# A change to a kernel

A Trainium2 kernel in Tile for eight cores. Each change is traced through the code before it is run; then its result is given, and at the end why.

## The inputs

From the reference program:

~~~python
D_MODEL = 1024
BATCH = 1
SEQ = 512
DEPTH = 2
DA_HEADS = 4
DA_QK_DIM = 64
DA_V_DIM = 2 * DA_QK_DIM
DA_WIDTH = DA_HEADS * DA_V_DIM
Q_BLOCK = 128
HG_HEADS = 4
HG_K = 128
HG_V = 128
HG_KW = HG_HEADS * HG_K
HG_WIDTH = HG_HEADS * HG_V
HG_CHUNK = 64
SG_GROUPS = 8
SG_CHUNK = 128
SG_WIDTH = D_MODEL
SG_GROUP_DIM = SG_WIDTH // SG_GROUPS
REL_BUCKETS = 32
REL_MAX_DIST = 128
D_FF = -(-8 * D_MODEL // (3 * 256)) * 256
N_EVEN = (DEPTH + 1) // 2
N_ODD = DEPTH // 2
EVEN_SPLITS = (DA_WIDTH, DA_WIDTH, DA_WIDTH, HG_KW, HG_KW, HG_KW, HG_WIDTH, HG_WIDTH)
EVEN_IN = sum(EVEN_SPLITS)
ODD_IN = 2 * SG_WIDTH
EPS = 1e-6
kernel_name = 'hybrid_diffattn_hgrn2_sgu_encoder'
_drawn_inputs = setup_float32
def setup_float32(seed: int = 0) -> dict:
    key = jax.random.key(0)
    ks = jax.random.split(key, 22)
    def nrm(k, shape, scale):
        return jax.random.normal(k, shape, jnp.float32) * scale
    return {
        'x': nrm(ks[0], (BATCH, SEQ, D_MODEL), 1.0),
        'rel_bias': nrm(ks[1], (REL_BUCKETS, DA_HEADS), 0.5),
        'norm_mix': 1.0 + nrm(ks[2], (DEPTH, D_MODEL), 0.02),
        'norm_ffn': 1.0 + nrm(ks[3], (DEPTH, D_MODEL), 0.02),
        'norm_final': 1.0 + nrm(ks[4], (D_MODEL,), 0.02),
        'w_in_even': nrm(ks[5], (N_EVEN, D_MODEL, EVEN_IN), D_MODEL ** -0.5),
        'w_out_even': nrm(ks[6], (N_EVEN, DA_WIDTH + HG_WIDTH, D_MODEL), (DA_WIDTH + HG_WIDTH) ** -0.5),
        'lambda_q1': nrm(ks[7], (N_EVEN, DA_QK_DIM), 0.1),
        'lambda_k1': nrm(ks[8], (N_EVEN, DA_QK_DIM), 0.1),
        'lambda_q2': nrm(ks[9], (N_EVEN, DA_QK_DIM), 0.1),
        'lambda_k2': nrm(ks[10], (N_EVEN, DA_QK_DIM), 0.1),
        'da_subln': 1.0 + nrm(ks[11], (N_EVEN, DA_V_DIM), 0.02),
        'hg_lb_fwd': nrm(ks[12], (N_EVEN, HG_KW), 0.1),
        'hg_lb_bwd': nrm(ks[13], (N_EVEN, HG_KW), 0.1),
        'hg_norm': 1.0 + nrm(ks[14], (N_EVEN, HG_V), 0.02),
        'w_in_odd': nrm(ks[15], (N_ODD, D_MODEL, ODD_IN), D_MODEL ** -0.5),
        'sg_norm': 1.0 + nrm(ks[16], (N_ODD, SG_WIDTH), 0.02),
        'sg_w': nrm(ks[17], (N_ODD, SG_GROUPS, SG_CHUNK, SG_CHUNK), SG_CHUNK ** -0.5),
        'sg_b': 1.0 + nrm(ks[18], (N_ODD, SG_GROUPS, SG_CHUNK), 0.1),
        'w_out_odd': nrm(ks[19], (N_ODD, SG_WIDTH, D_MODEL), SG_WIDTH ** -0.5),
        'w_ffn_in': nrm(ks[20], (DEPTH, D_MODEL, 2 * D_FF), D_MODEL ** -0.5),
        'w_ffn_out': nrm(ks[21], (DEPTH, D_FF, D_MODEL), D_FF ** -0.5),
    }
def setup_float32(seed=0):
    import zlib
    import numpy as np
    out = dict(_drawn_inputs(seed))
    spreads = {}
    factors = {'norm_ffn': 3.325,
     'norm_final': 23.544,
     'lambda_q2': 6.661,
     'lambda_k2': 8.0,
     'da_subln': 4.415,
     'hg_norm': 6.483,
     'sg_norm': 106.75,
     'lambda_q1': 64.0,
     'lambda_k1': 64.0,
     'sg_b': 21.487}
    for name, (base, spread) in spreads.items():
        noise = np.random.default_rng([zlib.crc32(name.encode()), seed]).standard_normal(out[name].shape)
        drawn = base * np.exp(spread * noise) if base else spread * noise
        out[name] = __import__('jax').numpy.asarray(drawn.astype(out[name].dtype))
    for name, factor in factors.items():
        out[name] = (out[name] * factor).astype(out[name].dtype)
    return out
def setup_inputs():
    return {k: jnp.asarray(v).astype(jnp.bfloat16) for k, v in setup_float32(0).items()}
~~~

## The kernel

This version passes the check below. Parts that the changes do not touch are left out, as marked.

~~~python
import contextlib
import numpy as np
import ml_dtypes
import concourse.bass as bass
from concourse import mybir
ALL = ("core_a", "core_b", "hbm")
BF = mybir.dt.bfloat16
F32 = mybir.dt.float32
ACT = mybir.ActivationFunctionType
OP = mybir.AluOpType
AX = mybir.AxisListType
G = [list(range(8))]
EPS = 1e-6
LEVELS = [64, 32, 16, 8, 4, 2, 1]
NL = 9 * 128
def input_shard_spec():
    return {
        "rel_bias": (None, ("core_a", "core_b")),
        "sg_w": (None, ALL, None, None),
        "sg_b": (None, ALL, None),
        "sg_norm": (None, ALL),
    }
def _bucket(rel):
    n = abs(rel)
    base = 16 if rel > 0 else 0
    if n < 8:
        return base + n
    for i, t in enumerate((12, 16, 23, 32, 46, 64, 91)):
        if n < t:
            return base + 8 + i
    return base + 15
def _scan_matrices():
    M = np.zeros((128, NL), np.float32)
    for li, B in enumerate(LEVELS):
        for t in range(128):
            mid = (t // (2 * B)) * 2 * B + B
            if t >= mid:
                M[mid:t + 1, li * 128 + t] = 1
            else:
                M[t + 1:mid, li * 128 + t] = 1
    for t in range(128):
# ... lines 42 to 44 left out
def _block_masks():
    m = np.zeros((128, 5, 32), np.float32)
    for li, B in enumerate((8, 4, 2, 1)):
        for j in range(128):
            for i in range(32):
                jj = j % 32
                if jj // (2 * B) == i // (2 * B) and (jj // B) % 2 == 0 and (i // B) % 2 == 1:
                    m[j, li, i] = 1
    for j in range(128):
        m[j, 4, j % 32] = 1
    return m
CW = NL + 160 + 768
SW = 128 + 128 + 64
def _constants():
    M = _scan_matrices()
# ... lines 60 to 62 left out
    K = _block_masks()
    Kr = K[::-1, :, ::-1]
    cb = np.zeros((8, 128, CW), np.float32)
    for c in range(8):
        cb[c, :, 0:NL] = M if c % 2 == 0 else Mr
        cb[c, :, NL:NL + 160] = (K if c % 2 == 0 else Kr).reshape(128, 160)
        for li, B in enumerate((64, 32, 16)):
            first = ((np.arange(128) // B) % 2 == 0).astype(np.float32)
            kf = first if c % 2 == 0 else 1 - first
            o = NL + 160 + li * 128
            cb[c, :, o:o + 128] = kf
# ... lines 74 to 90 left out
    for c in range(2):
        for d in range(5):
            for m in range(255):
                blk = 128 * (d - 1) * (1 if c % 2 == 0 else -1)
                oh[_bucket(blk + m - 127), c * 1280 + d * 256 + m] = 1
    bf = ml_dtypes.bfloat16
    return cb.astype(bf), cs.astype(bf), cf, oh.astype(bf)
def kernel(tc, ins, outs):
    nc = tc.nc
    PE, DVE, AC, POOL, SP = nc.tensor, nc.vector, nc.scalar, nc.gpsimd, nc.sync
    out = outs[0][0]
    cb_d, cs_d, cf_d, oh_d = (nc.inline_tensor(a, name=n) for a, n in zip(_constants(), ("k_cb", "k_cs", "k_cf", "k_oh")))
    pid = SP.partition_id()
    par = pid % 2
    head = pid // 2
    x = ins["x"][0]
    with contextlib.ExitStack() as st:
        sb = st.enter_context(tc.sbuf_pool(name="sb", bufs=1))
        wk = st.enter_context(tc.sbuf_pool(name="wk", bufs=2))
        bg = st.enter_context(tc.sbuf_pool(name="bg", bufs=8))
        pools = [tc.psum_pool(name="ps", bufs=5), tc.psum_pool(name="pp", bufs=3)]
        pools = [(p, p.__enter__()) for p in pools]
        ps, psd = pools[0][1], pools[1][1]
        def bank(name, dt=F32):
            return ps.tile([128, 512 if dt == F32 else 1024], dt, name=name, tag="ps")
        def bank2(name, dt=F32):
            return psd.tile([128, 512 if dt == F32 else 1024], dt, name=name, tag="pd")
        tc.keep_in_program_order(AC.preload_act_table_set("natural_log_exp_and_others"))
        cs = sb.tile([128, SW], BF, name="cs")
        AC.dma_start(out=cs[:], in_=cs_d[:, :])
        nrow0 = sb.tile([8, 128], BF, name="nrow0")
        POOL.dma_start(out=nrow0[:], in_=ins["norm_mix"][0].rearrange("(k p) -> k p", p=128))
        nrow = sb.tile([35, 128], BF, name="nrow")
        POOL.dma_start(out=nrow[0:16, :], in_=ins["norm_mix"][:, :].rearrange("l (k p) -> (l k) p", p=128))
        oh = sb.tile([32, 1280], BF, name="oh")
        rb = sb.tile([32, 1], BF, name="rb")
        POOL.dma_start(out=rb[:], in_=ins["rel_bias"][:, :])
        POOL.dma_start(out=nrow[16:32, :], in_=ins["norm_ffn"][:, :].rearrange("l (k p) -> (l k) p", p=128))
        POOL.dma_start(out=nrow[32:33, :], in_=ins["hg_norm"][:, :])
        POOL.dma_start(out=nrow[33:34, :], in_=ins["da_subln"][:, :])
        POOL.dma_start(out=nrow[34:35, :], in_=ins["sg_norm"][:, :])
        lamt = sb.tile([128, 4, 64], BF, name="lamt")
        for i, n in enumerate(("lambda_q1", "lambda_k1", "lambda_q2", "lambda_k2")):
            POOL.dma_start(out=lamt[:, i, :], in_=ins[n][0].partition_broadcast(128))
        xt = []
        xr = x.rearrange("(b p) d -> b p d", p=128)
        for a in range(4):
            t = [par * 3, par + 1, 2 - par, 3 - par * 3][a]
            xa = bg.tile([128, 1024], BF, name=f"x{a}", tag="ev")
            SP.dma_start(out=xa[:], in_=xr[bass.ds(t, 1)].squeeze(0))
            xt.append(xa[:])
        W = ins["w_in_even"][0].rearrange("(k p) n -> p k n", p=128)
        win = sb.tile([128, 8, 896], BF, name="win", tag="win")
        wtok, wch = win[:, :, 0:384], win[:, :, 384:896]
        def load_w(dst, off):
            SP.dma_start(out=dst, in_=W[:, :, bass.ds(off, 128)])
        cb = sb.tile([128, CW], BF, name="cb")
        cf = sb.tile([128, 258], F32, name="cf")
        load_w(wtok[:, :, 0:128], 2048 + par * 512 + head * 128)
        load_w(wch[:, :, 0:128], 1536 + head * 128)
        SP.dma_start(out=cb[:], in_=cb_d[bass.ds(pid, 1)].squeeze(0))
        load_w(wtok[:, :, 128:256], 3072 + head * 128)
        SP.dma_start(out=oh[:], in_=oh_d[:, bass.ds(par * 1280, 1280)])
        SP.dma_start(out=cf[:], in_=cf_d[bass.ds(pid, 1)].squeeze(0))
        load_w(wch[:, :, 128:256], 512 + head * 128)
        load_w(wch[:, :, 256:384], 0 + head * 128)
        load_w(wtok[:, :, 256:384], 1024 + head * 128)
        load_w(wch[:, :, 384:512], 3584 + head * 128)
        wfi = [None, None]
        def load_wfi(l, gate=None, part=(0, 2)):
            if wfi[l] is None:
                wfi[l] = sb.tile([128, 8, 704], BF, name=f"wfi{l}", tag=("wfi", "win")[l])
            w = wfi[l]
            Wf = ins["w_ffn_in"][l].rearrange("(k p) n -> p k n", p=128)
            for h in range(*part):
                if gate is not None:
                    tc.keep_in_program_order(POOL.tensor_copy(w[0:1, 0, 352 * h:352 * h + 1], gate))
                SP.dma_start(out=w[:, :, 352 * h:352 * h + 352], in_=Wf[:, :, bass.ds(pid * 352 + 2816 * h, 352)])
        wfo = [[None] * 3, [None] * 3]
        def load_wfo(l, c, gate=None, part=(0, 4)):
            m = 96 if c == 2 else 128
            if wfo[l][c] is None:
                wfo[l][c] = sb.tile([128, 8, 1024], BF, name=f"wfo{l}{c}", tag=f"wfo{c}")
            w = wfo[l][c]
            Wo = ins["w_ffn_out"][l].rearrange("(r f) n -> f r n", r=8)
            for q in range(*part):
                if gate is not None:
                    tc.keep_in_program_order(POOL.tensor_copy(w[0:1, 2 * q, 0:1], gate))
                SP.dma_start(out=w[0:m, 2 * q:2 * q + 2], in_=Wo[c * 128:c * 128 + m, 2 * q:2 * q + 2])
        MT = cb[:, 0:NL]
        masks = cb[:, NL:NL + 160].rearrange("p (l i) -> p l i", i=32)
        I, J = cs[:, 0:128], cs[:, 128:256]
# ... lines 183 to 187 left out
        nhalf = sb.tile([128, 64], F32, name="nhalf")
        DVE.memset(nhalf[:], -0.5)
        neg1 = sb.tile([128, 1], F32, name="neg1")
        DVE.memset(neg1[:], -1.0)
        ones128 = sb.tile([128, 128], BF, name="ones128")
        DVE.memset(ones128[:], 1.0)
        onesb = ones128[:, 0:1]
        one1 = sb.tile([1, 128], BF, name="one1")
        DVE.memset(one1[:], 1.0)
        def warm(n, r=1):
            w = bank("warm")
            rhs = ones128[:].unsqueeze(1).broadcast_to([128, r, 128])
            for i in range(n):
                tc.keep_in_program_order(PE.matmul(w[:, 0:128 * r].rearrange("p (r t) -> p r t", r=r), lhsT=ones128[:], rhs=rhs, start=True, stop=True))
        def rstd_of(ms, name, eps=True):
            w = ms.shape[-1]
            r = sb.tile([ms.shape[0], w], F32, name=name)
            if eps:
                POOL.tensor_scalar(r[:], ms, EPS, None, OP.add)
                ms = r[:]
            POOL.tensor_tensor(r[:], ms, nhalf[0:ms.shape[0], 0:w], OP.pow)
            return r
        epst = sb.tile([128, 1], F32, name="epst")
        DVE.memset(epst[:], EPS)
        def rstd_act(ms, out_, tmp):
            AC.activation(tmp, ms, ACT.Ln, bias=epst[0:ms.shape[0]])
            AC.activation(out_, tmp, ACT.Exp, scale=-0.5)
        def sig(dst, src, n, name, tag=None):
            e = wk.tile([128, n], BF, name=name + "e", tag="sge")
            AC.activation(e[:], src, ACT.Exp, scale=-1.0)
            DVE.tensor_scalar(e[:], e[:], 2.0 ** 63, None, OP.min)
            l = wk.tile([128, n], F32, name=name + "l", tag="sgl")
            AC.activation(l[:], e[:], ACT.Ln, bias=1.0)
            AC.activation(dst, l[:], ACT.Exp, scale=-1.0)
        warm(50)
        gT0 = sb.tile([128, 8], F32, name="gT0")
# ... lines 224 to 226 left out
        hnT = sb.tile([128, 8, 512], BF, name="hnT", tag="hn")
        ssx = sb.tile([128, 4], F32, name="ssx")
        for a in range(4):
            junk = wk.tile([128, 1024], BF, name="junk", tag="junk")
            if a % 2 == 0:
                AC.activation(junk[:], xt[a], ACT.Square, scale=1.0 / 32, accum_out=ssx[:, a:a + 1])
            else:
                DVE.scalar_tensor_tensor(junk[:], xt[a], 1.0 / 1024, xt[a], OP.mult, OP.mult, accum_out=ssx[:, a:a + 1])
            r = sb.tile([128, 2], F32, name=f"rx{a}")
            rstd_act(ssx[:, a:a + 1], r[:, 0:1], r[:, 1:2])
            dr = wk.tile([128, 128], BF, name="dr", tag="vn")
            AC.activation(dr[:], I, ACT.Copy, scale=r[:, 0:1])
            T = slice(a * 128, (a + 1) * 128)
            for h in range(2):
# ... lines 241 to 243 left out
                if h == 0:
                    DVE.tensor_tensor(hnT[:, 0:4, T], tp[:].rearrange("p (k t) -> p k t", k=4), gT0[:, 0:4].unsqueeze(2).broadcast_to([128, 4, 128]), OP.mult)
                else:
                    DVE.tensor_tensor(hnT[:, 4:6, T], tp[:, 0:256].rearrange("p (k t) -> p k t", k=2), gT0[:, 4:6].unsqueeze(2).broadcast_to([128, 2, 128]), OP.mult)
                    for k in range(2, 4):
                        AC.activation(hnT[:, 4 + k, T], tp[:, k * 128:(k + 1) * 128], ACT.Copy, scale=gT0[:, 4 + k:5 + k])
        kk = sb.tile([128, 4, 128], BF, name="kk")
        itok = sb.tile([128, 4, 128], BF, name="itok", tag="s6")
        vtok = sb.tile([128, 4, 128], BF, name="vtok", tag="s7")
        payA = sb.tile([128, 8, 4, 16], BF, name="payA")
        payB = sb.tile([128, 8, 4, 16], BF, name="payB")
# ... lines 255 to 259 left out
        def chan(lo, n, name):
            p = bank(name)
            for k in range(8):
                PE.matmul(p[:, 0:n], lhsT=wch[:, k, lo:lo + 128], rhs=hnT[:, k, 0:n], start=k == 0, stop=k == 7)
            return p
        def tok(lo, tiles, name):
            p = bank(name)
            for a in range(tiles):
                for k in range(8):
                    PE.matmul(p[:, a * 128:(a + 1) * 128], lhsT=hnT[:, k, a * 128:(a + 1) * 128], rhs=wtok[:, k, lo:lo + 128], start=k == 0, stop=k == 7)
            return p
        pq = chan(0, 512, "pq")
        ez = sb.tile([128, 512], BF, name="ez")
        lT = sb.tile([128, 4, 128], BF, name="lT", tag="s5")
        for u in range(2):
            U = slice(256 * u, 256 * u + 256)
# ... lines 276 to 278 left out
        gT = sb.tile([128, 35], F32, name="gT")
# ... lines 280 to 284 left out
        subc = sb.tile([128, 1], F32, name="subc")
        DVE.tensor_scalar(subc[:], gT[:, 33:34], 0.8, None, OP.mult)
        bd = nc.dram_tensor("bd_scr", [1408], BF)
        brow = sb.tile([1, 1408], BF, name="brow", tag="wfo2")
        POOL.memset(brow[:, 1280:1408], 0.0)
        for lo, hi in ((0, 512), (512, 1024), (1024, 1280)):
            pb = bank("pb")
            PE.matmul(pb[0:1, 0:hi - lo], lhsT=rb[:], rhs=oh[:, lo:hi], start=True, stop=True)
            DVE.tensor_copy(brow[:, lo:hi], pb[0:1, 0:hi - lo])
        SP.dma_start(out=bd[:], in_=brow[0])
        hank = sb.tile([128, 5, 128], BF, name="hank")
        bap = bd[:]
        hank_src = bass.AP(bap.tensor, bap.offset, [[1, 128], [256, 5], [1, 128]])
        SP.dma_start(out=hank[:], in_=hank_src)
        xown = sb.tile([128, 512], BF, name="xown")
        xo = x.rearrange("(b r p) (h f) -> r h b p f", b=4, p=16, h=2)
        for h in range(2):
            SP.dma_start(out=xown[64 * h:64 * h + 64, :], in_=xo[bass.ds(pid, 1)].squeeze(0)[h])
        woe = sb.tile([128, 8, 1024], BF, name="woe", tag="wo")
        for q in range(2):
            SP.dma_start(out=woe[:, 4 * q:4 * q + 4], in_=ins["w_out_even"][0].rearrange("(k p) n -> p k n", p=128)[:, 4 * q:4 * q + 4])
        load_wfi(0)
        wuv = sb.tile([128, 8, 256], BF, name="wuv")
        Wd = ins["w_in_odd"][0].rearrange("(k p) n -> p k n", p=128)
        load_wfo(0, 0)
        r4 = lambda t: t[:].rearrange("p (a i) -> p a i", a=4)
        qT = sb.tile([128, 512], BF, name="qT", tag="s0")
        dk = sb.tile([128, 512], BF, name="dk", tag="s1")
        dq = sb.tile([128, 256], BF, name="dq")
        E = sb.tile([128, 9, 4, 128], BF, name="E", tag="wfo1")
        def decays(c):
            for a in range(4):
                pd = bank2("pd")
                PE.matmul(pd[:, 0:384], lhsT=lT[:, a, :], rhs=MT[:, c * 384:(c + 1) * 384], start=True, stop=True)
                AC.activation(E[:, 3 * c:3 * c + 3, a, :], pd[:, 0:384].rearrange("p (l i) -> p l i", l=3), ACT.Exp, scale=-1.0)
        lz = wk.tile([128, 512], F32, name="lz", tag="sgl")
        AC.activation(lz[:], ez[:], ACT.Ln, bias=1.0)
        fz = wk.tile([128, 512], BF, name="fz", tag="sge")
# ... lines 323 to 325 left out
        kT = sb.tile([128, 512], BF, name="kT", tag="s2")
# ... lines 327 to 331 left out
        sq = wk.tile([128, 512], BF, name="sq", tag="act")
# ... lines 333 to 342 left out
        km = sb.tile([128, 3, 512], BF, name="km")
        qm = sb.tile([128, 3, 512], BF, name="qm")
        for m_, t_, h_ in ((km, kT, half_k), (qm, qT, half_q)):
            for l in (2, 0, 1):
                (POOL if l == 2 else DVE).tensor_tensor(m_[:, l].rearrange("p (a i) -> p a i", a=4), r4(t_), h_[:, l, :].unsqueeze(1).broadcast_to([128, 4, 128]), OP.mult)
        Kx = sb.tile([128, 8, 512], BF, name="Kx", tag="wfo2")
        Qx = sb.tile([128, 8, 512], BF, name="Qx")
# ... lines 350 to 355 left out
        DVE.tensor_tensor(Kx[:, 6], Ef[:, 6], kT[:], OP.mult)
        POOL.tensor_tensor(Kx[:, 7], Ef[:, 8], kT[:], OP.mult)
        DVE.tensor_tensor(Qx[:, 6], Ef[:, 6], qT[:], OP.mult)
        POOL.tensor_tensor(Qx[:, 7], Ef[:, 7], qT[:], OP.mult)
        xk = lambda l, a: Kx[:, l, a * 128:(a + 1) * 128]
        xq = lambda l, a: Qx[:, l, a * 128:(a + 1) * 128]
        T32 = sb.tile([128, 4], F32, name="T32")
        DVE.tensor_scalar(T32[:], E[:, 7, :, 127], m0, None, OP.mult)
        DVE.scalar_tensor_tensor(T32[:], E[:, 7, :, 0], m1, T32[:], OP.mult, OP.add)
        QX = sb.tile([128, 3, 128], BF, name="QX")
# ... lines 366 to 368 left out
        attT = sb.tile([128, 4, 128], BF, name="attT")
# ... lines 370 to 379 left out
        for qa in range(2):
            es, rs = [], []
            ess.append((es, rs))
            for s in range(2):
                pss = bank("pss")
                P = slice(64 * s, 64 * s + 64)
                PE.matmul(pss[:], lhsT=dq[P, qa * 128:(qa + 1) * 128], rhs=dk[P, :], start=True, stop=False)
                PE.matmul(pss[:], lhsT=J, rhs=hank[:, 1 - qa:5 - qa, :], start=False, stop=True)
                nm = sb.tile([128, 1], F32, name=f"nm{qa}{s}")
                DVE.tensor_reduce(nm[:], pss[:], AX.X, OP.max, negate=True)
                e = wk.tile([128, 512], BF, name=f"e{s}", tag=("hi", "lo")[s])
                sm = sb.tile([128, 1], F32, name=f"sm{qa}{s}")
                AC.activation(e[:], pss[:], ACT.Exp, bias=nm[:], accum_out=sm[:])
                r = sb.tile([128, 1], F32, name=f"r{qa}{s}")
# ... lines 394 to 396 left out
        attc = sb.tile([128, 6, 128], BF, name="attc")
        PAIRS = [(0, 1), (0, 2), (0, 3), (1, 2), (1, 3), (2, 3)]
        rhsq = {(0, 1): xq(7, 1), (0, 2): QX[:, 0, :], (0, 3): QX[:, 1, :], (1, 2): xq(7, 2), (1, 3): QX[:, 2, :], (2, 3): xq(7, 3)}
        msk = sb.tile([128, 5, 4, 32], BF, name="msk")
        for l0, l1 in ((4, 5), (0, 4)):
# ... lines 402 to 404 left out
            for lv in range(l0, l1):
                for a in range(4):
                    for q in range(4):
                        s1 = slice(a * 128 + 32 * q, a * 128 + 32 * q + 32)
                        s2 = slice(32 * q, 32 * q + 32)
                        L, R = (kT[:, s1], qT[:, s1]) if lv == 4 else (Kx[:, 3 + lv, s1], Qx[:, 3 + lv, s1])
# ... lines 411 to 421 left out
        sg = wk.tile([128, 256], BF, name="sg", tag="xc")
# ... lines 423 to 425 left out
        le = sb.tile([128, 2, 64], F32, name="le")
        POOL.tensor_tensor(le[:, 0], lamt[:, 0], lamt[:, 1], OP.mult)
        POOL.tensor_tensor(le[:, 1], lamt[:, 2], lamt[:, 3], OP.mult)
        ls = sb.tile([128, 2], F32, name="ls")
        DVE.tensor_reduce(ls[:], le[:], AX.X, OP.add)
        lx = sb.tile([128, 2], F32, name="lx")
        AC.activation(lx[:], ls[:], ACT.Exp)
        nlam = sb.tile([128, 1], F32, name="nlam")
        DVE.scalar_tensor_tensor(nlam[:], lx[:, 1:2], -0.2, lx[:, 0:1], OP.add, OP.subtract)
        pTs = []
        for qa in range(2):
            es, rs = ess[qa]
            c2 = sb.tile([128, 1], F32, name=f"c2{qa}")
            DVE.tensor_tensor(c2[:], rs[1][:], nlam[:], OP.mult)
            dg = wk.tile([128, 2, 128], BF, name="dg", tag="vn")
# ... lines 441 to 446 left out
            pT = wk.tile([128, 4, 128], BF, name="pT", tag="pT")
            pTs.append(pT)
            for h in range(2):
                H = slice(2 * h, 2 * h + 2)
                src = tp[:].rearrange("p (k q) -> p k q", k=4)[:, H]
                if h == 0:
                    DVE.tensor_copy(pT[:, H], src)
                else:
                    AC.activation(pT[:, H], src, ACT.Copy)
        pa4 = pat[:].rearrange("p (a i) -> p a i", a=4)
# ... lines 457 to 479 left out
        gA = sb.tile([128, 8, 4, 16], BF, name="gA")
        gB = sb.tile([128, 8, 4, 16], BF, name="gB")
        fl = lambda t: t[:].rearrange("p R b t -> p R (b t)")
        with tc.collective(replica_groups=G, shared_outs=[gA[:], gB[:]], sems=2) as cc:
            ra, rb_ = cc.sems
            i1 = cc.remote_dma_broadcast_einops(fl(gB), fl(payB), remote_sem=rb_, rearrange="R p S f -> S p R f")
            i2 = cc.remote_dma_broadcast_einops(fl(gA), fl(payA), remote_sem=ra, rearrange="R p S f -> S p R f")
            cc.wait_inc(rb_, i1, acquire=[gB[:]])
            cc.wait_inc(ra, i2, acquire=[gA[:]])
        oT = sb.tile([128, 8, 64], BF, name="oT")
        b4 = lambda ap: ap.rearrange("p h (b t) -> p h b t", b=4)
        def rev(ap):
            d = [list(e) for e in ap.ap]
            st_, n = d[2]
            d[2] = [-st_, n]
            return bass.AP(ap.tensor, ap.offset + st_ * (n - 1), d)
        ob = sb.tile([128, 4, 64], BF, name="ob")
        og = sb.tile([128, 4, 64], BF, name="og")
        oa = sb.tile([128, 4, 64], BF, name="oa")
        sqo = wk.tile([128, 512], BF, name="sqo", tag="act")
# ... lines 500 to 512 left out
        rso = wk.tile([128, 512], F32, name="rso", tag="ft")
        rsb = wk.tile([128, 512], BF, name="rsb", tag="xc")
        for u, src, gc in ((1, og, hgc), (0, oa, subc[:])):
            U = slice(256 * u, 256 * u + 256)
# ... lines 517 to 520 left out
        def proj_begin(res):
            ps_ = [bank("op0"), bank("op1")]
            for u in range(2):
                for i, r in enumerate(res):
                    PE.matmul(ps_[u][:, 0:256], lhsT=I, rhs=r[:, 256 * u:256 * u + 256], start=i == 0, stop=False, skip_group_check=True)
            return ps_
        def proj_steps(p, steps, last, after0=None, between=None):
            n = len(steps)
            def one(i, u):
                l, w = steps[i]
                for h in range(2):
                    PE.matmul(p[u][64 * h:64 * h + 64, 0:256], lhsT=l, rhs=w[:, 512 * h + 256 * u:512 * h + 256 * u + 256], start=False, stop=last and i == n - 1, skip_group_check=True)
            if last:
                for u in range(2):
                    for i in range(n):
                        one(i, u)
                        if u == 1 and i == n // 2 - 1 and between is not None:
                            between()
                    if u == 0 and after0 is not None:
                        after0()
            else:
                for i in range(n):
                    for u in range(2):
                        one(i, u)
        def square_sum(p, name):
            junk = wk.tile([128, 512], BF, name=name + "j", tag="junk")
            s = sb.tile([128, 2], F32, name=name + "s")
            for u in range(2):
                AC.activation(junk[:, 256 * u:256 * u + 256], p[u][:, 0:256], ACT.Square, scale=1.0 / 32, accum_out=s[:, u:u + 1])
            pp = bank("rpp")
            for u in range(2):
                PE.matmul(pp[:, 0:1], lhsT=foldp, rhs=s[:, u:u + 1], start=u == 0, stop=u == 1)
            return pp[:, 0:1]
        class Spread:
            def __init__(self, p, name, g):
                self.p, self.name, self.gv = p, name, g.rearrange("p (h j) -> p j h", h=2)
                self.hi = wk.tile([128, 512], BF, name=name + "hi", tag="hi")
                self.lo = wk.tile([128, 512], BF, name=name + "lo", tag="lo")
                self.mine = wk.tile([128, 4, 128], BF, name=name + "m", tag="mine")
            def evac(self, u):
                for j in (2 * u, 2 * u + 1):
                    c0 = 128 * (j % 2)
                    DVE.tensor_copy(self.hi[:, 128 * j:128 * j + 128], self.p[u][:, c0:c0 + 128])
            def turn(self, u):
                ptr = bank(f"gt{u}", BF)
                for j in (2 * u, 2 * u + 1):
                    c0 = 128 * (j % 2)
                    PE.transpose(ptr[:, c0:c0 + 128], self.hi[:, 128 * j:128 * j + 128], I)
                for j in (2 * u, 2 * u + 1):
                    c0 = 128 * (j % 2)
                    DVE.tensor_tensor(self.mine[:, j, :].rearrange("p (h t) -> p h t", h=2), ptr[:, c0:c0 + 128].rearrange("p (h t) -> p h t", h=2), self.gv[:, j, :].unsqueeze(2).broadcast_to([128, 2, 64]), OP.mult)
            def send(self):
                name, mine = self.name, self.mine
                self.evac(1)
                self.turn(1)
                ev = [bg.tile([128, 8, 128], BF, name=f"{name}e{q}", tag="ev") for q in range(4)]
                with tc.collective(replica_groups=G, shared_outs=[e[:] for e in ev], sems=4) as cc:
                    incs = []
                    for q in range(4):
                        incs.append(cc.remote_dma_broadcast_einops(ev[q][:], mine[:, q, :], remote_sem=cc.sems[q], repeat="R p f -> S p R f"))
                    for q in range(4):
                        cc.wait_inc(cc.sems[q], incs[q], acquire=[ev[q][:]])
                pp = square_sum(self.p, name)
                s2 = sb.tile([128, 1], F32, name=name + "q")
                DVE.tensor_scalar(s2[:], pp, EPS, None, OP.add)
                self.r1 = rstd_of(s2[:], name + "t", eps=False)
                warm(5, 4)
                for u in range(2):
                    U = slice(256 * u, 256 * u + 256)
                    DVE.tensor_tensor(self.lo[:, U], self.p[u][:, 0:256], self.hi[:, U], OP.subtract)
                self.ev = ev
                return (self.hi, self.lo), ev
            def send_rstd(self):
                name = self.name
                sd = sb.tile([64, 64], F32, name=name + "sd")
                DVE.tensor_scalar(sd[:], fold[0:64], self.r1[0:64], None, OP.mult)
                pp = bank("npp")
                PE.matmul(pp[:, 0:64], lhsT=onesf[0:64], rhs=sd[:], start=True, stop=True)
                r = sb.tile([128, 64], F32, name=name + "r")
                DVE.tensor_copy(r[:], pp[:, 0:64])
                ra = sb.tile([128, 8, 64], F32, name=name + "ra", tag="ra")
                with tc.collective(replica_groups=G, shared_outs=[ra[:]], sems=1) as cc:
                    inc = cc.remote_dma_broadcast_einops(ra[:], r[:], remote_sem=cc.sems[0], repeat="R p f -> S p R f")
                    cc.wait_inc(cc.sems[0], inc, acquire=[ra[:]])
                return ra, r[0:1, 0:1]
        def proj_spread(p, steps, name, g):
            sp = Spread(p, name, g)
            proj_steps(p, steps, True, after0=lambda: sp.evac(0), between=lambda: sp.turn(0))
            return sp
        def piece(ev, j, h):
            return ev[j][:, :, 64 * h:64 * h + 64]
        woo = [None]
        def load_woo(q, gate):
            if q == 0:
                woo[0] = sb.tile([128, 8, 1024], BF, name="woo", tag="wo")
            tc.keep_in_program_order(POOL.tensor_copy(woo[0][0:1, 4 * q, 0:1], gate))
            SP.dma_start(out=woo[0][:, 4 * q:4 * q + 4], in_=ins["w_out_odd"][0].rearrange("(k p) n -> p k n", p=128)[:, 4 * q:4 * q + 4])
        def ffn(l, sp, nxt):
            res, ev = sp.send()
            banks = [bank(f"f{i}") for i in range(6)]
            def fin_mm(js):
                for c in range(3):
                    m = 96 if c == 2 else 128
                    for gu in range(2):
                        for j in js:
                            for h in range(2):
                                PE.matmul(banks[2 * c + gu][0:m, :].rearrange("m (R t) -> m R t", R=8), lhsT=wfi[l][:, j + 4 * h, 352 * gu + 128 * c:352 * gu + 128 * c + m], rhs=piece(ev, j, h), start=j == 0 and h == 0, stop=j == 3 and h == 1)
            fin_mm((0,))
            ra, g0 = sp.send_rstd()
            if l == 0:
                load_wfo(0, 1, gate=g0, part=(3, 4))
                load_wfo(0, 2, gate=g0)
                for o in (128, 0):
                    tc.keep_in_program_order(POOL.tensor_copy(wuv[0:1, 0, o:o + 1], g0))
                    SP.dma_start(out=wuv[:, :, o:o + 128], in_=Wd[:, :, bass.ds(pid * 128 + 8 * o, 128)])
            else:
                load_wfo(1, 0, gate=g0, part=(3, 4))
                load_wfo(1, 1, gate=g0)
                load_wfo(1, 2, gate=g0, part=(0, 2))
            fin_mm((1, 2, 3))
            raf = ra[:].rearrange("p R t -> p (R t)")
            p = None
            for c in range(3):
                m = 96 if c == 2 else 128
                pg, pu = banks[2 * c], banks[2 * c + 1]
                t = wk.tile([128, 512], F32, name="ft", tag="ft")
                DVE.tensor_tensor(t[0:m, :], pg[0:m, :], raf[0:m, :], OP.mult)
                sl = wk.tile([128, 512], F32, name="sl", tag="sl")
                AC.activation(sl[0:m, :], t[0:m, :], ACT.Silu)
                DVE.tensor_tensor(sl[0:m, :], sl[0:m, :], raf[0:m, :], OP.mult)
                act = wk.tile([128, 512], BF, name="act", tag="act")
                DVE.tensor_tensor(act[0:m, :], pu[0:m, :], sl[0:m, :], OP.mult)
                ga = sb.tile([128, 8, 64], BF, name=f"ga{c}", tag=f"s{5 + c}")
                with tc.collective(replica_groups=G, shared_outs=[ga[0:m]], sems=1) as cc:
                    (recv,) = cc.sems
                    inc = cc.remote_dma_broadcast_einops(ga[0:m], act[0:m, :].rearrange("p (R t) -> p R t", R=8), remote_sem=recv, rearrange="R p S f -> S p R f")
                    cc.wait_inc(recv, inc, acquire=[ga[0:m]])
                if c == 0:
                    p = proj_begin(res)
                if c == 0 and l == 0:
                    load_woo(0, act[0:1, 0:1])
                if c == 2 and l == 0:
                    load_wfo(1, 0, gate=act[0:1, 0:1], part=(0, 2))
                if c == 1 and l == 1:
                    load_wfo(1, 2, gate=act[0:1, 0:1], part=(2, 4))
                steps = [(ga[0:m, R, :], wfo[l][c][0:m, R, :]) for R in range(8)]
                if c < 2:
                    proj_steps(p, steps, False)
                elif nxt is not None:
                    return proj_spread(p, steps, *nxt)
                else:
                    proj_steps(p, steps, True)
            return p
        sgw = sb.tile([128, 128], BF, name="sgw")
        POOL.dma_start(out=sgw[:], in_=ins["sg_w"][0, 0])
        sgb = sb.tile([1, 128], BF, name="sgb")
        POOL.dma_start(out=sgb[:], in_=ins["sg_b"][0])
        gfin = sb.tile([128, 512], BF, name="gfin")
        for h in range(2):
            POOL.dma_start(out=gfin[64 * h:64 * h + 64, :], in_=ins["norm_final"][512 * h:512 * h + 512].partition_broadcast(64))
        load_wfo(0, 1, gate=payA[0:1, 0, 0, 0:1], part=(0, 3))
        p = proj_begin([xown])
        sp = proj_spread(p, [(oT[:, k, :], woe[:, k, :]) for k in (4, 5, 6, 7, 0, 1, 2, 3)], "fa_", gffn[0])
        sp = ffn(0, sp, ("od_", gmix1))
        swT = sb.tile([128, 128], BF, name="swT")
        pt = bank("psw", BF)
        PE.transpose(pt[:, 0:128], sgw[:], I)
        DVE.tensor_copy(swT[:], pt[:, 0:128])
        res, ev = sp.send()
        nat = lambda ap: ap.rearrange("p R (b t) -> p b R t", b=4)
        N4 = lambda ap: ap.rearrange("p (b R t) -> p b R t", b=4, R=8)
        pvv, puu = bank("pvv"), bank("puu")
        for v, j in ((1, 0), (0, 0), (1, 1), (1, 2), (1, 3), (0, 1), (0, 2), (0, 3)):
            for h in range(2):
                PE.matmul(N4((puu, pvv)[v][:]), lhsT=wuv[:, j + 4 * h, 128 * v:128 * v + 128], rhs=nat(piece(ev, j, h)), start=j == 0 and h == 0, stop=j == 3 and h == 1)
        ra, g0 = sp.send_rstd()
        load_woo(1, g0)
        vT = sb.tile([128, 512], BF, name="vT", tag="s0")
        uT = sb.tile([128, 512], BF, name="uT", tag="s1")
        vr_ = wk.tile([128, 512], F32, name="vr_", tag="ft")
        ur_ = wk.tile([128, 512], F32, name="ur_", tag="ft")
        DVE.tensor_tensor(N4(vr_[:]), N4(pvv[:]), nat(ra[:]), OP.mult)
        AC.activation(vT[:], vr_[:], ACT.Gelu)
        vq = wk.tile([128, 512], BF, name="vq", tag="hn")
        DVE.tensor_tensor(vq[:], vT[:], vT[:], OP.mult)
        vts = wk.tile([128, 512], BF, name="vts", tag="xc")
        DVE.tensor_scalar(vts[:], vT[:], gT[:, 34:35], None, OP.mult)
        pss_ = bank("pvs")
        for b in range(4):
            PE.matmul(pss_[:, b:b + 1], lhsT=vq[:, b * 128:(b + 1) * 128], rhs=onesb, start=True, stop=True)
        vss = sb.tile([128, 4], F32, name="vss")
        DVE.tensor_copy(vss[:], pss_[:, 0:4])
        pvt = bank("pvt", BF)
        for b in range(4):
            PE.transpose(pvt[:, b * 128:(b + 1) * 128], vts[:, b * 128:(b + 1) * 128], I)
        warm(7, 4)
        vg = sb.tile([128, 4, 128], BF, name="vg", tag="s2")
        DVE.tensor_copy(vg[:], pvt[:, 0:512].rearrange("p (b c) -> p b c", b=4))
        DVE.tensor_tensor(N4(ur_[:]), N4(puu[:]), nat(ra[:]), OP.mult)
        AC.activation(uT[:], ur_[:], ACT.Gelu)
        tc.keep_in_program_order(AC.preload_act_table_set("natural_log_exp_and_others"))
        vsa = sb.tile([128, 8, 4], F32, name="vsa")
        with tc.collective(replica_groups=G, shared_outs=[vsa[:]], sems=1) as cc:
            (recv,) = cc.sems
            inc = cc.remote_dma_broadcast_einops(vsa[:], vss[:], remote_sem=recv, repeat="R p f -> S p R f")
            cc.wait_inc(recv, inc, acquire=[vsa[:]])
        load_wfi(1, gate=vss[0:1, 0:1], part=(0, 1))
        vs1 = sb.tile([128, 4], F32, name="vs1")
        DVE.tensor_reduce(vs1[:], vsa[:].rearrange("p R b -> p b R"), AX.X, OP.add)
        vr = sb.tile([128, 4], F32, name="vr")
        AC.activation(vs1[:], vs1[:], ACT.Ln, scale=1.0 / 1024, bias=epst[:])
        AC.activation(vr[:], vs1[:], ACT.Exp, scale=-0.5)
        pgt = bank("pgate")
        PE.matmul(pgt[:].rearrange("c (b p) -> c b p", b=4), lhsT=one1[:, 0:128], rhs=sgb[:].unsqueeze(1).broadcast_to([1, 4, 128]), start=True, stop=False, skip_group_check=True)
        for b in range(4):
            vn = wk.tile([128, 128], BF, name="vn", tag="vn")
            DVE.tensor_scalar(vn[:], vg[:, b, :], vr[:, b:b + 1], None, OP.mult)
            PE.matmul(pgt[:, b * 128:(b + 1) * 128], lhsT=vn[:], rhs=swT[:], start=False, stop=b == 3, skip_group_check=True)
        warm(6, 4)
        gpay = sb.tile([128, 8, 64], BF, name="gpay", tag="s3")
        DVE.tensor_tensor(nat(gpay[:]), N4(pgt[:]), N4(uT[:]), OP.mult)
        ggot = sb.tile([128, 8, 64], BF, name="ggot", tag="s4")
        with tc.collective(replica_groups=G, shared_outs=[ggot[:]], sems=1) as cc:
            (recv,) = cc.sems
            inc = cc.remote_dma_broadcast_einops(ggot[:], gpay[:], remote_sem=recv, rearrange="R p S f -> S p R f")
            cc.wait_inc(recv, inc, acquire=[ggot[:]])
        load_wfi(1, gate=gpay[0:1, 0, 0:1], part=(1, 2))
        load_wfo(1, 0, gate=gpay[0:1, 0, 0:1], part=(2, 3))
        p = proj_begin(res)
        sp = proj_spread(p, [(ggot[:, k, :], woo[0][:, k, :]) for k in range(8)], "fb_", gffn[1])
        p = ffn(1, sp, None)
        tc.keep_in_program_order(AC.preload_act_table_set("natural_log_exp_and_others"))
        pp = square_sum(p, "fin")
        pgf = wk.tile([128, 512], F32, name="pgf", tag="ft")
        for u in range(2):
            U = slice(256 * u, 256 * u + 256)
            DVE.tensor_tensor(pgf[:, U], p[u][:, 0:256], gfin[:, U], OP.mult)
        r = sb.tile([128, 2], F32, name="fr")
        rstd_act(pp, r[:, 0:1], r[:, 1:2])
        hn = wk.tile([128, 512], BF, name="hnf", tag="hi")
        fin = sb.tile([128, 8, 512], BF, name="fin", tag="hn")
        ov = out.rearrange("(b R p) (h f) -> h b p R f", b=4, R=8, h=2)
        with tc.collective(replica_groups=G, shared_outs=[fin[0:64], fin[64:128]], sems=2) as cc:
            incs = []
            for h in range(2):
                H = slice(64 * h, 64 * h + 64)
                if h == 0:
                    DVE.tensor_scalar(hn[H], pgf[H], r[H, 0:1], None, OP.mult)
                else:
                    AC.activation(hn[H], pgf[H], ACT.Copy, scale=r[H, 0:1])
                incs.append(cc.remote_dma_broadcast_einops(fin[H], hn[H], remote_sem=cc.sems[h], repeat="R p f -> S p R f"))
            for h in range(2):
                cc.wait_inc(cc.sems[h], incs[h], acquire=[fin[64 * h:64 * h + 64]])
        for h in range(2):
            for b in range(4):
                r0 = 64 * h + 16 * b
                (SP, AC)[b % 2].dma_start(out=ov[h, b], in_=fin[r0:r0 + 16])
~~~

## The check

Each version is built for the chip and then run in the instruction-level simulator with its race detector on. The run must end, and the outputs must be finite and agree with the reference within bounds. A version can fail by a data race, a semaphore race, a deadlock, NaN or inf, wrong values, a read of memory that it has not written, or a refusal by the build. The simulator fills memory that was never written with NaN and refuses most reads of bytes that still belong to an earlier tile. Tile gives a tile its slot at its first write; tiles of one tag take their slots in the order in which the code first writes them, while other ready work may be reordered; a deadlock over slots is found when the kernel is built. The race detector takes semaphore waits and drains, with what follows from them, as order. Queue order serves between TensorE's matmuls and transposes, except in the row-tile case below; on another engine it does not order a compute instruction's write after an earlier compute instruction's read, whatever the distance. It also counts as data races, when nothing orders them, two engines on one PSUM bank and 32-partition quadrant, reads included; two matmuls from different row tiles of one tiling mode into one bank and quadrant; and two Pool instructions in which different Q7 cores both read or both write the same 16 partitions, the cores being counted from each operand's start partition. A wait on an engine's compute instruction covers its earlier compute instructions. Most reads of SBUF or PSUM bytes last written under another tensor's name are refused, padding included.

## Change 1, to the kernel above

~~~diff
--- before.py
+++ after.py
@@ -618,26 +618,18 @@
         def ffn(l, sp, nxt):
             res, ev = sp.send()
             banks = [bank(f"f{i}") for i in range(6)]
-            def fin_mm(js):
-                for c in range(3):
-                    m = 96 if c == 2 else 128
+            for c in range(3):
+                m = 96 if c == 2 else 128
+                for j in range(4):
                     for gu in range(2):
-                        for j in js:
-                            for h in range(2):
-                                PE.matmul(banks[2 * c + gu][0:m, :].rearrange("m (R t) -> m R t", R=8), lhsT=wfi[l][:, j + 4 * h, 352 * gu + 128 * c:352 * gu + 128 * c + m], rhs=piece(ev, j, h), start=j == 0 and h == 0, stop=j == 3 and h == 1)
-            fin_mm((0,))
-            ra, g0 = sp.send_rstd()
+                        for h in range(2):
+                            PE.matmul(banks[2 * c + gu][0:m, :].rearrange("m (R t) -> m R t", R=8), lhsT=wfi[l][:, j + 4 * h, 352 * gu + 128 * c:352 * gu + 128 * c + m], rhs=piece(ev, j, h), start=j == 0 and h == 0, stop=j == 3 and h == 1)
+                    if c == 0 and j == 0:
+                        ra, g0 = sp.send_rstd()
             if l == 0:
-                load_wfo(0, 1, gate=g0, part=(3, 4))
                 load_wfo(0, 2, gate=g0)
-                for o in (128, 0):
-                    tc.keep_in_program_order(POOL.tensor_copy(wuv[0:1, 0, o:o + 1], g0))
-                    SP.dma_start(out=wuv[:, :, o:o + 128], in_=Wd[:, :, bass.ds(pid * 128 + 8 * o, 128)])
             else:
-                load_wfo(1, 0, gate=g0, part=(3, 4))
-                load_wfo(1, 1, gate=g0)
-                load_wfo(1, 2, gate=g0, part=(0, 2))
-            fin_mm((1, 2, 3))
+                load_wfo(1, 1, gate=g0, part=(1, 3))
             raf = ra[:].rearrange("p R t -> p (R t)")
             p = None
             for c in range(3):
@@ -645,11 +637,24 @@
                 pg, pu = banks[2 * c], banks[2 * c + 1]
                 t = wk.tile([128, 512], F32, name="ft", tag="ft")
                 DVE.tensor_tensor(t[0:m, :], pg[0:m, :], raf[0:m, :], OP.mult)
-                sl = wk.tile([128, 512], F32, name="sl", tag="sl")
+                sl = wk.tile([128, 512], BF, name="sl", tag="sl")
                 AC.activation(sl[0:m, :], t[0:m, :], ACT.Silu)
-                DVE.tensor_tensor(sl[0:m, :], sl[0:m, :], raf[0:m, :], OP.mult)
+                tu = wk.tile([128, 512], BF, name="tu", tag="tu")
+                DVE.tensor_tensor(tu[0:m, :], pu[0:m, :], raf[0:m, :], OP.mult)
                 act = wk.tile([128, 512], BF, name="act", tag="act")
-                DVE.tensor_tensor(act[0:m, :], pu[0:m, :], sl[0:m, :], OP.mult)
+                DVE.tensor_tensor(act[0:m, :], tu[0:m, :], sl[0:m, :], OP.mult)
+                ga_ = act[0:1, 0:1]
+                if l == 0 and c == 0:
+                    for o in (128, 0):
+                        tc.keep_in_program_order(POOL.tensor_copy(wuv[0:1, 0, o:o + 1], ga_))
+                        SP.dma_start(out=wuv[:, :, o:o + 128], in_=Wd[:, :, bass.ds(pid * 128 + 8 * o, 128)])
+                elif l == 0 and c == 1:
+                    load_woo(0, ga_)
+                elif l == 1 and c == 0:
+                    load_wfo(1, 1, gate=ga_, part=(3, 4))
+                    load_wfo(1, 2, gate=ga_, part=(0, 2))
+                elif l == 1 and c == 1:
+                    load_wfo(1, 2, gate=ga_, part=(2, 4))
                 ga = sb.tile([128, 8, 64], BF, name=f"ga{c}", tag=f"s{5 + c}")
                 with tc.collective(replica_groups=G, shared_outs=[ga[0:m]], sems=1) as cc:
                     (recv,) = cc.sems
@@ -657,12 +662,8 @@
                     cc.wait_inc(recv, inc, acquire=[ga[0:m]])
                 if c == 0:
                     p = proj_begin(res)
-                if c == 0 and l == 0:
-                    load_woo(0, act[0:1, 0:1])
-                if c == 2 and l == 0:
-                    load_wfo(1, 0, gate=act[0:1, 0:1], part=(0, 2))
-                if c == 1 and l == 1:
-                    load_wfo(1, 2, gate=act[0:1, 0:1], part=(2, 4))
+                if l == 0 and c == 2:
+                    load_wfo(1, 0, gate=ga_, part=(0, 3))
                 steps = [(ga[0:m, R, :], wfo[l][c][0:m, R, :]) for R in range(8)]
                 if c < 2:
                     proj_steps(p, steps, False)
@@ -691,10 +692,12 @@
         N4 = lambda ap: ap.rearrange("p (b R t) -> p b R t", b=4, R=8)
         pvv, puu = bank("pvv"), bank("puu")
         for v, j in ((1, 0), (0, 0), (1, 1), (1, 2), (1, 3), (0, 1), (0, 2), (0, 3)):
+            if v and j == 1:
+                ra, g0 = sp.send_rstd()
+                load_woo(1, g0)
+                load_wfo(1, 0, gate=g0, part=(3, 4))
             for h in range(2):
                 PE.matmul(N4((puu, pvv)[v][:]), lhsT=wuv[:, j + 4 * h, 128 * v:128 * v + 128], rhs=nat(piece(ev, j, h)), start=j == 0 and h == 0, stop=j == 3 and h == 1)
-        ra, g0 = sp.send_rstd()
-        load_woo(1, g0)
         vT = sb.tile([128, 512], BF, name="vT", tag="s0")
         uT = sb.tile([128, 512], BF, name="uT", tag="s1")
         vr_ = wk.tile([128, 512], F32, name="vr_", tag="ft")
@@ -719,12 +722,12 @@
         DVE.tensor_tensor(N4(ur_[:]), N4(puu[:]), nat(ra[:]), OP.mult)
         AC.activation(uT[:], ur_[:], ACT.Gelu)
         tc.keep_in_program_order(AC.preload_act_table_set("natural_log_exp_and_others"))
+        load_wfi(1, gate=vss[0:1, 0:1], part=(0, 1))
         vsa = sb.tile([128, 8, 4], F32, name="vsa")
         with tc.collective(replica_groups=G, shared_outs=[vsa[:]], sems=1) as cc:
             (recv,) = cc.sems
             inc = cc.remote_dma_broadcast_einops(vsa[:], vss[:], remote_sem=recv, repeat="R p f -> S p R f")
             cc.wait_inc(recv, inc, acquire=[vsa[:]])
-        load_wfi(1, gate=vss[0:1, 0:1], part=(0, 1))
         vs1 = sb.tile([128, 4], F32, name="vs1")
         DVE.tensor_reduce(vs1[:], vsa[:].rearrange("p R b -> p b R"), AX.X, OP.add)
         vr = sb.tile([128, 4], F32, name="vr")
@@ -739,13 +742,13 @@
         warm(6, 4)
         gpay = sb.tile([128, 8, 64], BF, name="gpay", tag="s3")
         DVE.tensor_tensor(nat(gpay[:]), N4(pgt[:]), N4(uT[:]), OP.mult)
+        load_wfi(1, gate=gpay[0:1, 0, 0:1], part=(1, 2))
+        load_wfo(1, 1, gate=gpay[0:1, 0, 0:1], part=(0, 1))
         ggot = sb.tile([128, 8, 64], BF, name="ggot", tag="s4")
         with tc.collective(replica_groups=G, shared_outs=[ggot[:]], sems=1) as cc:
             (recv,) = cc.sems
             inc = cc.remote_dma_broadcast_einops(ggot[:], gpay[:], remote_sem=recv, rearrange="R p S f -> S p R f")
             cc.wait_inc(recv, inc, acquire=[ggot[:]])
-        load_wfi(1, gate=gpay[0:1, 0, 0:1], part=(1, 2))
-        load_wfo(1, 0, gate=gpay[0:1, 0, 0:1], part=(2, 3))
         p = proj_begin(res)
         sp = proj_spread(p, [(ggot[:, k, :], woo[0][:, k, :]) for k in range(8)], "fb_", gffn[1])
         p = ffn(1, sp, None)
~~~

### Trace

1. The hunks, in order.
   - Hunk 1 (`ffn` head): `fin_mm` becomes a c, j, gu, h nest over `banks`, with `sp.send_rstd()` after c=0, j=0. For l=0, the calls `load_wfo(0, 1, gate=g0, part=(3, 4))` and the two `wuv` loads go, leaving `load_wfo(0, 2, gate=g0)`. For l=1, one call stays: `load_wfo(1, 1, gate=g0, part=(1, 3))`.
   - Hunk 2 (activation loop): `sl` becomes BF and a new BF tile `tu` (tag `tu`) takes up × `raf`. The gated loads of `wuv`, `woo` half 0, `wfo[1][1]` and `wfo[1][2]` move here, on `ga_`.
   - Hunk 3: the old gated loads go; `load_wfo(1, 0, gate=ga_, part=(0, 3))` comes at l=0, c=2.
   - Hunk 4 (odd layer): `send_rstd`, `load_woo(1, g0)` and `load_wfo(1, 0, gate=g0, part=(3, 4))` move into the loop at v=1, j=1.
   - Hunk 5: `load_wfi(1, ..., part=(0, 1))` moves before the `vsa` collective.
   - Hunk 6: `load_wfi(1, ..., part=(1, 2))` moves before the `ggot` collective, `load_wfo(1, 1, ..., part=(0, 1))` is added, and `load_wfo(1, 0, ..., part=(2, 3))` goes.

2. Hunk 1, accumulation. Do the six groups still begin and end once? For c=0, gu=0 the trips are (j,h) = (0,0), which has start, then (0,1), (1,0), ..., (3,1), which has stop. That is eight matmuls, the first with `start=j == 0 and h == 0`. A middle bank, `banks[3]` (c=1, gu=1), and the last, `banks[5]` with m=96, run the same eight. The gu groups interleave, but they sit in different tiles, each a full bank, so one group's clearing of bits cannot reach the other. The Trainium skill's page on PSUM gives the region cleared by the first matmul as one 2 KiB bank over the quadrants written. `start` and `stop` on this line are sound.

3. Hunk 1, slots. Does the new first-write order stall? It is f0, f1, `npp`, f2, f3, f4, f5, where formerly it was f0 to f5, then `npp`. The printed `ps` pool has five slots, and the passing code writes six banks before any is consumed, so a later pool must be set up in a part left out; its size is not guessed. The new order holds f0 and f1 at `npp` and never needs more live banks at once than the former one: `npp` is released by `DVE.tensor_copy(r[:], pp[:, 0:64])`, which needs only the `npp` matmul. That matmul's operand `sd` comes from `self.r1`, produced inside `send`, so it depends on no f bank. No cycle of waits arises here.

4. Hunk 1, the removed load. Who fills `wfo[0][1]`? `load_wfo` runs `for q in range(*part)` and writes `w[0:m, 2 * q:2 * q + 2]`. The remaining call with (0, 1) is `load_wfo(0, 1, gate=payA[0:1, 0, 0, 0:1], part=(0, 3))`.
   - q=0 fills rows 0, 1.
   - q=1 fills rows 2, 3.
   - q=2 fills rows 4, 5.
   - q=3, rows 6, 7, was filled by the deleted call. Nothing in the added lines names (0, 1): the new calls are (0, 2), (1, 1), (1, 2), (1, 0). Hunk line offsets agree with the `part=(0, 3)` line being untouched.

5. Are rows 6, 7 read? `steps = [(ga[0:m, R, :], wfo[l][c][0:m, R, :]) for R in range(8)]` with l=0, c=1 has R=0..7. `proj_steps(p, steps, False)` runs `one(i, u)` for all i, so steps 6 and 7 stream `wfo[0][1][:, 6, :]` and `[:, 7, :]` as `rhs`, four matmuls each (u, h). What is in those bytes? The tile is 8×1024 bf16 = 16384 bytes a partition; rows 6 and 7 are bytes 12288 to 16383. The earlier tenant of tag `wfo1` on the page is `E`, 9×4×128×2 = 9216 bytes, which stops short of 12288. No printed writer ever touched the range. The gate copies write `w[0:1, 2 * q, 0:1]` for q=0..2 only. So TensorE reads memory never written, on every schedule. Were some unseen tile in that slot, the bytes would belong to another tile and the read would be refused all the same.

6. The other weight tiles.
   - `wfo[0][2]`: default part (0, 4), complete.
   - `wfo[1][0]`: (0, 3) at l=0, c=2, then (3, 4) in the odd layer, complete.
   - `wfo[1][1]`: (0, 1) at `gpay`, (1, 3) on `g0`, (3, 4) on `ga_` at c=0, complete before `proj_steps` of c=1.
   - `wfo[1][2]`: (0, 2) at c=0 and (2, 4) at c=1, complete.
   - `wuv`: o=128 and o=0 at l=0, c=0, both halves, before the odd loop reads it.
   - `woo`: half 0 at l=0, c=1 makes the tile (`if q == 0`), half 1 in the odd loop, both before the `fb_` projection.
   
   Only `wfo[0][1]` is short.

7. Hunk 2, operands and space. `tu` reads one PSUM tensor (`pu`) and one SBUF tensor (`raf`), so the limit of one PSUM tensor input for VectorE holds; `act` then takes two SBUF inputs, both starting at partition 0. `tu[0:m]` and `sl[0:m]` are written before `act[0:m]` reads them. Space: `sl` goes from 2048 to 1024 bytes in two buffers, saving 2048; `tu` adds 2×1024 = 2048. Net zero. Rounding `sl` and `tu` to bf16 costs some accuracy ahead of a bf16 `act`; the size of this against the bounds cannot be formed.

8. Hunk 3, slot reuse. `load_wfo(1, 0, ..., part=(0, 3))` first-writes tag `wfo0`, whose tenant `wfo[0][0]` was last read by `proj_steps` of c=0, already written out by c=2. In hunk 6, `load_wfo(1, 1, ...)` reuses `wfo1` after the c=1 reads of `ffn(0)`. The gates come from `act` and `gpay`, which need neither new tile, so no cycle.

9. Hunk 4. The loop tuples hold v=1, j=1 once, so `send_rstd` runs once. `pvv` and `puu` were both opened by (1, 0) and (0, 0) before `npp`. `ra` is next read by the `vr_` line, after the loop. Closed by `cc.wait_inc(cc.sems[0], inc, acquire=[ra[:]])`.

10. Hunks 5 and 6, order. `vss` is written by `DVE.tensor_copy(vss[:], pss_[:, 0:4])` and `gpay` by its `DVE.tensor_tensor` before the moved gate copies read them; the Pool copies then stand ahead of collectives that do not feed them. The `win` slot's former reads, those in `chan` and `tok` among them, are long past. Nothing here precedes the missing load in effect.

11. Weighing. The certain fault is the missing q=3 of `wfo[0][1]`, met in `ffn(0)` at c=1, step 6. It happens on every schedule. The read itself is the fault; any NaN in the partial sum of `p` is its consequence, and would appear under E only if the check let the read pass. The rounding in step 7 comes later and is only possible. The forecast is a read of never-written memory.

Verdict before the run: it reads memory that it has not written, or goes out of bounds (chance of passing: 3 in 100).

### Result

The version read memory that it had not written, or went out of bounds.

~~~text
concourse.bass_interp.WorkerFailure: Worker process crashed during simulation: 1 (exit code 1), 2 (exit code 1), 3 (exit code 1), 4 (exit code 1), 5 (exit code 1), 6 (exit code 1), 7 (exit code 1), 8 (exit code 1)
Worker 1 raised RuntimeError: Attempt to read data for sbuf tensor wfo01_917 (id: 115) accessed memory that's uninitialized
(The other workers' errors are in this exception's `raised`, and on stderr.)
~~~

## Trying a fix

Steps 4 and 5 found this fault: the sbuf tensor wfo01_917 (id 115) is `wfo[0][1]`, short of its q=3 load, and workers 1 to 8 all crashed. Extending the remaining `part=(0, 3)` call supplies it without restoring the load that the change took off `g0`.

~~~diff
--- before.py
+++ after.py
@@ -680,5 +680,5 @@
         for h in range(2):
             POOL.dma_start(out=gfin[64 * h:64 * h + 64, :], in_=ins["norm_final"][512 * h:512 * h + 512].partition_broadcast(64))
-        load_wfo(0, 1, gate=payA[0:1, 0, 0, 0:1], part=(0, 3))
+        load_wfo(0, 1, gate=payA[0:1, 0, 0, 0:1], part=(0, 4))
         p = proj_begin([xown])
         sp = proj_spread(p, [(oT[:, k, :], woe[:, k, :]) for k in (4, 5, 6, 7, 0, 1, 2, 3)], "fa_", gffn[0])
~~~

The call now runs q=0 to 3, so rows 0 to 7 of `wfo[0][1]` are written before the c=1 projection reads them. The tile keeps its 16384 bytes per partition and its first write, so no slot or space total changes. The other weight tiles were counted complete. What remains is the bf16 rounding of `sl` and `tu`, which the first fault hid, and any ordering fault among the moved loads; both look less likely than a pass. Chance of passing: 88 in 100.

The patched version passed the check.

The run confirms that the missing q=3 load was the fault and that the rest of change 1 holds with it restored; the patched version was not run on a chip. The patch cures the fault and undoes no line of the change. It gives up the late gate: q=3 is now gated on `payA`, not on `g0`. A separate `part=(3, 4)` call in `ffn(0)` ahead of the c=1 projection is another place.

## Why change 1 failed

The rule that a version fails by a read of memory that it has not written comes from the check. Before the change, `load_wfo(0, 1, gate=g0, part=(3, 4))` completed what the `part=(0, 3)` line leaves open. By the code a chip would be harmed (not run): a quarter of this tile of `w_ffn_out` is never loaded, so leftover bytes enter the sums.

The trace in hindsight. Steps 4 and 5 decided it. Two slips did not affect this. Step 1 says of l=1 "one call stays", but `load_wfo(1, 1, gate=g0, part=(1, 3))` is an added line replacing a call without `part`. Step 4 says "the new calls are (0, 2)" and others; `load_wfo(0, 2, gate=g0)` is unchanged. The recounts of 9216, 12288 to 16383, and the net-zero space of step 7 hold. Step 3 rests on left-out lines for the later PSUM pool. Step 7's doubt over bf16 `sl` and `tu` is settled on the simulator: the patched version keeps both and passes. What steps 2, 3, 8, 9 and 10 conclude on accumulation, slots and order is borne out there too, since it keeps those hunks whole.

To carry over. When a change reshuffles loads split by `part=`, list the ranges issued for each tile and check that every block that is read is loaded before its first read, above all for a tile whose remaining load lies outside the diff.
